# A change to a kernel

A Trainium2 kernel in Tile. Each change is traced through the code before it is run; then its result is given, and at the end why.

## The inputs

From the reference program:

~~~python
D_MODEL = 1024
BATCH = 1
SEQ = 512
DEPTH = 2
HEAD_DIM = 64
SB_HEADS = D_MODEL // HEAD_DIM
SW_Q_HEADS = D_MODEL // HEAD_DIM
SW_KV_HEADS = max(1, SW_Q_HEADS // 8)
SW_GROUP = SW_Q_HEADS // SW_KV_HEADS
SW_IN = (SW_Q_HEADS + 2 * SW_KV_HEADS) * HEAD_DIM
WINDOW = 128
BLOCK = 128
ROPE_THETA = 500000.0
ROT_DIM = HEAD_DIM // 4
D_FF = ((8 * D_MODEL // 3 + 255) // 256) * 256
N_MIXERS = 2
N_SB_LAYERS = (DEPTH + 1) // 2
N_SW_LAYERS = DEPTH // 2
EPS = 1e-6
DEPTH_2 = 1
CHUNK = 64
N_META = 16
N_PAD = CHUNK - N_META
SSD_EXPAND = 2
SSD_D_INNER = SSD_EXPAND * D_MODEL
SSD_HEAD_DIM = 64
SSD_N_HEADS = SSD_D_INNER // SSD_HEAD_DIM
SSD_N_GROUPS = 8
SSD_HEADS_PER_GROUP = SSD_N_HEADS // SSD_N_GROUPS
SSD_D_STATE = 128
SSD_CONV_W = 4
SSD_CONV_DIM = SSD_D_INNER + 2 * SSD_N_GROUPS * SSD_D_STATE
SC_WIDTH = D_MODEL
SC_CONV_W = 3
N_BRANCH = 2
PEER_HEADS = 8
PEER_N_KEYS = 128
PEER_N_EXPERTS = PEER_N_KEYS * PEER_N_KEYS
PEER_D_KEY = 256
PEER_TOPK = 16
def setup_inputs(seed=0):
    out = dict(first_inputs(seed))
    for name, value in second_inputs(seed + 1).items():
        if name != "x":
            out[name + "_2"] = value
    return out
def setup_inputs(seed=0):
    import zlib
    import numpy as np
    out = dict(_drawn_inputs(seed))
    spreads = {}
    factors = {'sw_q_gain': 7.105,
     'sw_k_gain': 7.379,
     'sw_sinks': 45.138,
     'ssd_conv_b_2': 5.909,
     'ssd_d_2': 16.78,
     'ssd_norm_2': 4.543,
     'ln_ffn_2': 3.38}
    for name, (base, spread) in spreads.items():
        noise = np.random.default_rng([zlib.crc32(name.encode()), seed]).standard_normal(out[name].shape)
        drawn = base * np.exp(spread * noise) if base else spread * noise
        out[name] = __import__('jax').numpy.asarray(drawn.astype(out[name].dtype))
    for name, factor in factors.items():
        out[name] = (out[name] * factor).astype(out[name].dtype)
    return out
~~~

## The kernel

This version passes the check below. Parts that the changes do not touch are left out, as marked.

~~~python
import math
from contextlib import ExitStack, contextmanager
import concourse.bass as bass
import numpy as np
import concourse.tile as tile
from concourse import mybir
F32 = mybir.dt.float32
F32R = mybir.dt.float32r
BF = mybir.dt.bfloat16
I32 = mybir.dt.int32
U32 = mybir.dt.uint32
AF = mybir.ActivationFunctionType
OP = mybir.AluOpType
# ... lines 14 to 17 left out
T = 512
# ... lines 19 to 22 left out
NM = 16
TM = T + NM
HM = TM // 2
def halves(a, like):
    return a.rearrange("p (a b) -> p a b", a=2) if len(like.shape) == 3 else a
class Kernel:
    def __init__(self, tc, ctx, ins, sections):
# ... lines 30 to 34 left out
        self.main = ctx.enter_context(tc.tile_pool(name="main", bufs=1))
        self.wp = ctx.enter_context(tc.tile_pool(name="wp", bufs=1))
        self.chunks = []
        for name, first, n in sections:
            for c in range(n):
                self.chunks.append((name, first + c))
        self.raw = {}
# ... lines 42 to 48 left out
        self.xm = [self.main.tile([128, TM], F32, name=f"x{k}", tag=f"x{k}") for k in range(KD)]
        self.x = [t[:, NM:] for t in self.xm]
        self.consts()
    def name(self, p):
        self.uid += 1
        return f"{p}_{self.uid}"
# ... lines 55 to 58 left out
    def consts(self):
        nc, m = self.nc, self.main
# ... lines 61 to 71 left out
        t = pool.tile([128, 1024], F32, name=f"raw{i}", tag="raw", bufs=3)
        src = self.ins[name]
        self.nc.sync.dma_start(t, src[c])
        self.raw[i] = t
    def conv_chunk(self):
# ... lines 77 to 80 left out
        if i < len(self.chunks):
            while self.n_dma <= min(i + self.RAW - 2, len(self.chunks) - 1):
                self.dma_chunk()
            hi = self.wp.tile([128, 1024], F32R, name=f"hi{i}", tag="hi", bufs=self.CV)
            lo = self.wp.tile([128, 1024], F32R, name=f"lo{i}", tag="lo", bufs=self.CV)
            self.nc.scalar.copy(hi, self.raw[i])
            self.cv[i] = (hi, lo)
        self.lower(i - 1)
        self.dma_chunk()
    def lower(self, i):
        if i in self.raw:
            hi, lo = self.cv[i]
            self.lo_engine.tensor_tensor(lo, self.raw.pop(i), hi.bitcast(F32), op=OP.subtract)
# ... lines 94 to 97 left out
    def take(self, name, n=1, ahead=True):
# ... lines 99 to 102 left out
        if o == 0:
            self.cv.pop(i - 2, None)
            if ahead:
                self.convert_ahead()
        hi, lo = self.cv[i]
        s = slice(o * 128, (o + n) * 128)
        return hi[:, s], lo[:, s]
    def mm3(self, out, a, b, start, stop):
        ah, al = a
        bh, bl = b
        mm = self.nc.tensor.matmul
        mm(out, ah, bh, start=start, stop=False)
        mm(out, ah, bl, start=False, stop=False)
        mm(out, al, bh, start=False, stop=stop)
    def split(self, pool, src, tag, bufs, n=T, lo_engine=None):
        hi = pool.tile([128, n], F32R, name=self.name("sh"), tag=tag + "h", bufs=bufs)
        lo = pool.tile([128, n], F32R, name=self.name("sl"), tag=tag + "l", bufs=bufs)
        self.nc.scalar.copy(hi, src)
        (lo_engine or self.nc.vector).tensor_tensor(lo, src, hi.bitcast(F32), op=OP.subtract)
        return hi, lo
    def norm_begin(self, gain, wide=False):
        self.xg = [None] * KD
        self.ngain = gain
        self.nacc = None
        self.wide = wide
    def norm_tile(self, k, squares=True):
        nc = self.nc
        n = TM if self.wide else T
        x = self.xm[k] if self.wide else self.x[k]
        g = self.ngain[:, k:k + 1]
        hi = self.main.tile([128, TM], F32R, name=self.name("xh"), tag=f"xh{k}")[:, :n]
        lo = self.main.tile([128, TM], F32R, name=self.name("xl"), tag=f"xl{k}")[:, :n]
        nc.scalar.activation(hi, x, AF.Copy, scale=g)
        nc.vector.scalar_tensor_tensor(lo, x, g, hi.bitcast(F32), op0=OP.mult, op1=OP.subtract)
        self.xg[k] = (hi, lo)
        if squares:
            self.norm_square(k, nc.gpsimd)
    def norm_square(self, k, engine):
        nc = self.nc
        n = TM if self.wide else T
        x = self.xm[k] if self.wide else self.x[k]
        first = self.nacc is None
        sq = self.main.tile([128, TM], F32, name=self.name("sq"), tag="nacc" if first else "sq", bufs=1 if first else 2)[:, :n]
        nc.scalar.activation(sq, x, AF.Square)
        if first:
            self.nacc = sq
        else:
            engine.tensor_tensor(self.nacc, self.nacc, sq, op=OP.add)
    def rsqrt_guess(self, ms, n, parts=128):
        nc = self.nc
        ln = self.main.tile([128, TM], F32, name=self.name("ln"), tag="sq", bufs=2)[:parts, :n]
        r0 = self.main.tile([128, TM], F32, name=self.name("r0"), tag="sq", bufs=2)[:parts, :n]
        self.table("natural_log_exp_and_others")
        nc.scalar.activation(halves(ln, ms), ms, AF.Ln, bias=self.eps[:parts])
        nc.scalar.activation(r0, ln, AF.Exp, scale=-0.5)
        return ln, r0
    def rsqrt_refine(self, pool, ms, n, tag, guess, bufs=1, parts=128):
        nc = self.nc
        ln, r0 = guess
        r = pool.tile([128, n], F32, name=self.name("r"), tag=tag, bufs=bufs)[:parts]
# ... lines 163 to 166 left out
    def rsqrt(self, pool, ms, n, tag, bufs=1, parts=128):
        return self.rsqrt_refine(pool, ms, n, tag, self.rsqrt_guess(ms, n, parts), bufs, parts)
    def norm_end(self, psum, tag, bufs=None):
        ms = psum.tile([128, T], F32, name=self.name("ms"), tag=tag, **({"bufs": bufs} if bufs else {}))
        self.nc.tensor.matmul(ms, self.ones, self.nacc, start=True, stop=True)
        self.rstd = self.rsqrt(self.main, ms, T, "rstd")
    def norm_end_in(self, ms):
        for i in range(2):
            self.nc.tensor.matmul(ms[:, i, :HM], self.ones, self.nacc[:, i * HM:i * HM + HM], start=True, stop=True)
        self.rstd = self.rsqrt(self.main, ms[:, :, :HM], TM, "rstd")
    def ffn(self, i, j, ahead, side=iter(()), late=False):
        nc, tc = self.nc, self.tc
        gu, dn = f"gu{i}{j}", f"dn{i}{j}"
        with tc.tile_pool(name=self.name("ffn"), bufs=1, reuse_waits="tile") as sb, \
                tc.tile_pool(name=self.name("ffnp"), bufs=2, space=PSUM, reuse_waits="tile") as ps:
            for half in range(2):
                act = []
                for f in range(FH):
                    pg = ps.tile([128, T], F32, name=self.name("pg"), tag="g")
                    pu = ps.tile([128, T], F32, name=self.name("pu"), tag="u")
                    for p in (pg, pu):
                        for k in range(KD):
                            self.mm3(p, self.take(gu), self.xg[k], k == 0, k == KD - 1)
                        if half == 0 and f == 0 and p is (pu if late else pg):
# ... lines 191 to 200 left out
                    act.append(self.split(sb, ru, f"act{f}", 1))
# ... lines 202 to 218 left out
class SB(Kernel):
    def consts(self):
        super().consts()
        nc, m = self.nc, self.main
        it = m.tile([128, TM], F32, name="it", tag="sq", bufs=2)[:, :128]
# ... lines 224 to 235 left out
        self.ntri = m.tile([128, 128], F32R, name="ntri")
        nc.vector.tensor_scalar(self.ntri, it, 0.0, -1.0, op0=OP.is_le, op1=OP.mult)
        self.nones = m.tile([128, 128], F32R, name="nones")
        nc.vector.tensor_scalar(self.nones, it, 0.0, -1.0, op0=OP.mult, op1=OP.add)
    def rstd_columns(self, ps, tag):
        nc = self.nc
        pc = ps.tile([128, 8], F32, name=self.name("pc"), tag=tag)
        for t in range(4):
            nc.tensor.matmul(pc[:, 2 * t:2 * t + 2], self.rstd[:, t * 128:(t + 1) * 128], self.e0,
                             start=True, stop=True)
        rcol = self.main.tile([128, 8], F32, name=self.name("rcol"), tag="rcol")
        nc.vector.tensor_copy(rcol, pc)
        return rcol
    ZOFF = (0, 512, 1024, 896)
    def sb_attention(self, ahead):
        nc, tc = self.nc, self.tc
        mm = nc.tensor.matmul
        with tc.tile_pool(name="sb", bufs=1, reuse_waits="tile") as sb, \
                tc.tile_pool(name="aps", bufs=1, space=PSUM, reuse_waits="tile") as ps:
# ... lines 255 to 266 stand in the diff
                        yield
                if held:
                    yield
# ... lines 270 to 278 stand in the diff
                    for to, src in ((rows, hi), (others, hi if j % 2 else lo)):
                        nc.sync.dma_start(both[to, e].bitcast(F32), src[rows].bitcast(F32))
                cur[j] = (both, lo)
                yield
            def vproj(c, banks=None):
                w = []
                def evac(u, p):
                    for e in range(2):
                        t = 2 * u + e
                        r = self.rcol[:, 2 * t:2 * t + 1]
                        to = vs[c, t] = sb.tile([128, 2, 4, 64], F32R, name=self.name("v"), tag=f"v{t}", bufs=2)
                        src = p[:, e * 256:e * 256 + 256].rearrange("p (a b d) -> p a b d", a=2, b=2)
                        nc.scalar.activation(to[:, :, 0::3], src, AF.Copy, scale=r)
                        for b in range(2):
# ... lines 293 to 299 stand in the diff
                        for e in range(2):
                            t = 2 * u + e
                            s = slice(t * 128, t * 128 + 128)
                            xh, xl = self.xg[k]
                            self.mm3(p[:, e * 256:e * 256 + 256], (xh[:, s], xl[:, s]), w[k],
                                     k == 0 and e == 0, k == KD - 1 and e == 1)
                        if k == 3:
                            if u:
                                self.convert_ahead()
                            yield
                    if banks is None:
                        evac(u, p)
                    yield
                if banks:
                    for u in range(2):
                        evac(u, banks[u])
                        yield
            PO = {}
# ... lines 318 to 324 stand in the diff
                        o = (d - 1) % 3 * 512
                        PO[d] = PO["z"][:, o:o + 512]
                for p in range(p0, p1):
                    self.mm3(PO[d], self.take("sbo"), (oh[p], ol[p]), p == 0, p == 7)
            Z, S, W, PV = {}, {}, {}, {}
            def cols(i):
# ... lines 331 to 341 stand in the diff
                mm(second, self.idb, self.mstrict2, start=False, stop=True)
                mm(z[:, 1024:1152], self.idb, self.mstrict, start=False, stop=True)
                zz = z[:, :1280]
                a = S[h] = sb.tile([128, 1280], F32, name=self.name("a"), tag="a", bufs=2)
                nc.scalar.activation(a, zz, AF.Abs)
                nc.scalar.activation(a, a, AF.Exp, scale=-1.0)
                nc.scalar.activation(a, a, AF.Ln, bias=1.0)
            def logs(h):
                a = S[h]
                nc.vector.scalar_tensor_tensor(a, Z[h][:, :1280], 0.0, a, op0=OP.max, op1=OP.add)
                sh = sb.tile([128, 1280], F32R, name=self.name("sh"), tag="sh", bufs=1)
# ... lines 353 to 369 stand in the diff
                    for n in range(2):
                        mm(z[:, c], self.ntri, S[h][0][n][:, c], start=False, stop=False, skip_group_check=True)
                    for n in range(2):
                        mm(z[:, c.start + 128:cols(i).stop], self.nones, S[h][i + 1][n], start=False, stop=n == 1,
                           skip_group_check=True)
                e = sb.tile([128, 1280], F32, name=self.name("e"), tag="a", bufs=2)
                nc.scalar.activation(e, z[:, :1280], AF.Exp)
                eh = sb.tile([128, 1280], F32R, name=self.name("eh"), tag="eh", bufs=1)
                nc.scalar.copy(eh, e)
                el = sb.tile([128, 1280], F32R, name=self.name("el"), tag="el", bufs=1)
                nc.gpsimd.tensor_tensor(el, e, eh.bitcast(F32), op=OP.subtract)
                W[h] = (eh, el)
            def values(h):
                p, odd = divmod(h, 2)
# ... lines 384 to 390 stand in the diff
                    for n in range(2):
                        mm(pv[:, i * 128:512], v, W[h][n][:, cols(i)], start=i == 0 and n == 0, stop=i == 3 and n == 1)
                nc.scalar.copy(oh[p][rows], pv[rows])
                lo = ol[p][rows]
                nc.vector.tensor_tensor(lo, pv[rows], oh[p][rows].bitcast(F32), op=OP.subtract)
                nc.vector.tensor_tensor(lo, pv[others], lo.bitcast(F32), op=OP.add)
            def filler():
                for n in SB_FILL:
                    yield from proj(n) if n < 16 else vproj(n - 16)
            first = three()
            at = [first[:, o:o + 512] for o in (0, 512, 1024)]
            q0, k0, v0, q1 = proj(0, None, True), proj(1, at[0], True), vproj(0, at[1:]), proj(2, three()[:, :512])
            for _ in range(2):
                next(q0)
            self.norm_end(ps, "pv")
            for _ in range(2):
                next(k0)
            self.rcol = self.rstd_columns(ps, "pv")
            next(q0)
# ... lines 410 to 418 left out
            parts = {"score": score, "logs": logs, "values": values, "cumsum": cumsum}
# ... lines 420 to 422 left out
            for s in range(18):
                for f, lag in SB_SLOT:
# ... lines 425 to 429 left out
                    elif 0 <= s - lag < 16:
                        parts[f]((s - lag) ^ 1)
# ... lines 432 to 437 left out
            for ds in ((0,), (1, 2, 3), (4, 5), (6,), (7,)):
# ... lines 439 to 441 left out
                for d in ds:
                    nc.vector.scalar_tensor_tensor(self.x[d], PO[d], 1.0, self.x[d], op0=OP.mult, op1=OP.add)
# ... lines 444 to 450 left out
def blocks(w, order):
    K, M = w.shape
# ... lines 453 to 464 left out
def sb_sections():
    out = [("sbqk", 0, 2), ("sbv", 0, 2), ("sbqk", 2, 1)]
    q = 3
    for n in SB_FILL:
        if n < 16:
            out.append(("sbqk", q, 1))
            q += 1
        else:
            out.append(("sbv", 2 * (n - 16), 2))
# ... lines 474 to 489 left out
def shape_constants():
# ... lines 491 to 503 left out
    parts = {"perm": perm, "blk64": blk, "m0": m0, "m1": m1, "freq": freq[:, None], "sgn": sgn[:, None]}
    at, cols = {}, []
    n = 0
    for name, v in parts.items():
        at[name] = slice(n, n + v.shape[1])
        n += v.shape[1]
        cols.append(v.astype(np.float32))
    return np.ascontiguousarray(np.concatenate(cols, 1)), at
class SW(SB):
    def rope_tables(self, sb):
# ... lines 514 to 529 left out
        for bits in (5, 13, 21, 29):
            c = math.floor(rest * 2 ** bits) / 2.0 ** bits
            cs.append(c)
            rest -= c
        cs.append(rest)
# ... lines 535 to 555 left out
    def sw_attention(self, ahead):
        nc, tc = self.nc, self.tc
        mm = nc.tensor.matmul
        with tc.tile_pool(name="sw", bufs=1, reuse_waits="tile") as sb:
# ... lines 560 to 564 left out
            with tc.tile_pool(name="swps", bufs=1, space=PSUM, reuse_waits="tile") as ps:
                st = {}
                def bank(tag, n=T, bufs=1):
                    return ps.tile([128, n], F32, name=self.name(tag), tag=tag, bufs=bufs)
                def proj(j):
                    p = bank("pj", bufs=2)
# ... lines 571 to 579 left out
                    if j != 1:
                        sq = sb.tile([128, T], F32, name=self.name("sq"), tag="qsq", bufs=2)
                        nc.scalar.activation(sq, q, AF.Square)
                        st["sq", j] = sq
                    yield
                def normed(j):
                    if not 0 <= j < 10:
                        return
                    ms = st["ms", j] = bank("mp")
                    mm(ms, self.c("blk64"), st["sq", j], start=True, stop=True)
# ... lines 590 to 612 left out
                def rope_end(j):
# ... lines 614 to 622 left out
                    hi, lo = self.split(sb, q, "qr", 1, lo_engine=nc.gpsimd)
                    both = sb.tile([128, 2, T], F32R, name=self.name("qb"), tag="qb", bufs=2)
                    for e in range(2):
                        rows = slice(64 * e, 64 * e + 64)
                        move(both[rows, e], hi[rows])
                        move(both[64 - 64 * e:128 - 64 * e, e], lo[rows])
                    st["r", j] = both
                def spread_keys():
                    st["kd"] = []
                    for g in range(2):
                        kh, kl = (sb.tile([128, T], F32R, name=f"k{n}{g}") for n in "hl")
                        own, other = slice(64 * g, 64 * g + 64), slice(64 - 64 * g, 128 - 64 * g)
                        k = st["r", 0][own]
                        nc.scalar.copy(kh[own], k)
                        nc.vector.tensor_tensor(kl[own], k, kh[own].bitcast(F32), op=OP.subtract)
                        move(kh[other], kh[own])
                        move(kl[other], kl[own])
                        st["kd"].append((kh, kl))
                def value_tokens():
                    p = bank("mp")
# ... lines 643 to 645 left out
                    nc.scalar.copy(vt, p)
                    st["vt"] = vt
                def score(h):
# ... lines 649 to 651 left out
                    z = [bank("sca"), bank("scb")]
                    both, (kh, kl) = st["r", j], st["kd"][h // 8]
                    for n in range(4):
                        k0 = max(n - 1, 0) * 128
                        t, k = slice(n * 128, n * 128 + 128), slice(k0, k0 + 256)
                        out = z[n // 2][:, n % 2 * 256:n % 2 * 256 + 256]
                        mm(out, both[:, h % 2, t], kl[:, k], start=True, stop=False)
                        mm(out, both[:, h % 2, t], kh[:, k], start=False, stop=True)
# ... lines 660 to 670 left out
                def scales(h):
# ... lines 672 to 676 left out
                    for n in range(4):
                        c = slice(0, 256 if n else 128)
                        nc.vector.tensor_scalar(s[:, n, c], s[:, n, c], den[:, n:n + 1], None, op0=OP.mult)
                def weights(h):
# ... lines 681 to 683 left out
                    pt = [bank("pta"), bank("ptb")]
# ... lines 685 to 689 left out
                    nc.scalar.copy(w[:, :512], pt[0])
                    nc.scalar.copy(w[:, 512:], pt[1][:, :384])
                    st["w", h] = w
                def values(h):
# ... lines 694 to 696 left out
                    if not odd:
                        st["o"] = bank("o")
                    g = h // 8
                    rows = slice(64 * odd, 64 * odd + 64)
                    o, w, vt = st["o"], st["w", h], st["vt"]
                    for t in (0, 2, 1, 3):
                        c = slice(t * 128, min(t * 128 + 256, 512))
                        mm(o[rows, c], vt[:, t * 128 + 64 * g:t * 128 + 64 * g + 64], w[:, 2 * t * 128:min(2 * t * 128 + 256, 896)],
# ... lines 705 to 707 left out
                PO = {}
                def out_part(d, p0, p1):
                    if d not in PO:
                        if d in (3, 4):
                            PO[d] = bank("sca" if d == 3 else "scb")
                        else:
                            PO[d] = bank("mp") if d in (2, 7) else bank("pj", bufs=2)
                    for p in range(p0, p1):
                        self.mm3(PO[d], self.take("swo"), (oh[p], ol[p]), p == 0, p == 7)
# ... lines 717 to 755 left out
                for ds in SW_LAST:
# ... lines 757 to 759 left out
                    for d in ds:
                        nc.vector.scalar_tensor_tensor(self.x[d], PO[d], 1.0, self.x[d], op0=OP.mult, op1=OP.add)
                        ahead(d)
    def split2(self, pool, src, name):
        hi = pool.tile([128, T], F32R, name=name + "h")
        lo = pool.tile([128, T], F32R, name=name + "l")
        self.nc.scalar.copy(hi, src)
        self.nc.vector.tensor_tensor(lo, src, hi.bitcast(F32), op=OP.subtract)
        return hi, lo
    def sw_setup(self, pool):
        a, self.at = shape_constants()
        self.cst = pool.tile([128, a.shape[1]], F32, name="cst")
# ... lines 772 to 785 left out
NG = 8
COLS = {}
_n = 0
for _name, _w in (("gains", 48), ("ln_mix", 8), ("ln_ffn", 8), ("convw", 128), ("convb", 32), ("d", 16), ("normg", 16),
                  ("scw", 24), ("qkg", 2)):
    COLS[_name] = slice(_n, _n + _w)
    _n += _w
NCOLS = _n
STARTS = (0, 16, 144, 272, 400)
ENDS = (16, 144, 272, 400, 528)
PLAN = [
    [("scores",), ("rows",), ("means",)],
# ... lines 798 to 813 left out
def merged(main, filler):
    for n in main:
# ... lines 816 to 821 left out
class Mix(SW):
    def load_cols(self):
        self.cols = self.main.tile([128, NCOLS], F32, name="cols")
        self.nc.sync.dma_start(self.cols, self.ins["cols"])
    def col(self, name, i=None, n=1):
        c = self.cols[:, COLS[name]]
        return c if i is None else c[:, i:i + n]
    def mix(self, ahead):
        nc, tc = self.nc, self.tc
        mm = nc.tensor.matmul
        v = nc.vector
        with ExitStack() as ctx:
            sb = ctx.enter_context(tc.tile_pool(name="mix", bufs=1, reuse_waits="tile"))
            ps = ctx.enter_context(tc.tile_pool(name="mixps", bufs=1, space=PSUM, reuse_waits="tile"))
            def tile(tag, n, bufs=1, dt=F32):
                return sb.tile([128, n], dt, name=self.name(tag), tag=tag, bufs=bufs)
            def wide():
                return ps.tile([128, 2, 512], F32, name=self.name("pj"), tag="pj", bufs=2)
            def bank(tag="m", bufs=3):
                return ps.tile([128, T], F32, name=self.name(tag), tag=tag, bufs=bufs)
# ... lines 842 to 845 left out
            def project(section, is_wide, evac):
                p = wide()
                for k in range(KD):
# ... lines 849 to 851 left out
                    if is_wide:
                        for i in range(2):
                            s = slice(i * HM, i * HM + HM)
# ... lines 855 to 857 left out
                    if k == 3:
                        while late:
                            late.pop(0)()
# ... lines 861 to 869 left out
            ah = sb.tile([128, TM], F32R, name="ah")
            al = sb.tile([128, TM], F32R, name="al")
# ... lines 872 to 878 left out
            with ExitStack() as ssd_ctx:
                ss = ssd_ctx.enter_context(tc.tile_pool(name="ssd", bufs=1, reuse_waits="tile"))
                def stile(tag, n, bufs=1, dt=F32, parts=128):
                    return ss.tile([parts, n], dt, name=self.name(tag), tag=tag, bufs=bufs)
# ... lines 883 to 891 left out
                xpad = [stile(f"xpad{i}", TM + 3) for i in range(2)]
# ... lines 893 to 895 left out
                def proj_group(g):
                    G[g] = {}
                    def conv(which, ct, bufs):
                        def evac(p):
                            t = xpad[ct % 2]
                            scaled(t[:, 3:], p, True)
                            c = stile("x" + which, TM, bufs)
                            w = self.col("convw", 4 * ct, 4)
                            nc.scalar.activation(c, t[:, 3:], AF.Identity, scale=w[:, 3:4], bias=self.col("convb", ct))
                            def taps():
                                for k in range(3):
                                    v.scalar_tensor_tensor(c, t[:, 2 - k:TM + 2 - k], w[:, 2 - k:3 - k], c,
                                                           op0=OP.mult, op1=OP.add)
                                G[g][which] = c
                            late.append(taps)
# ... lines 911 to 923 left out
                def out_group(g):
                    for d in range(0, KD, 2):
# ... lines 926 to 930 left out
                        if g == 0:
                            nc.scalar.copy(out, po)
# ... lines 933 to 935 left out
                def scan(g):
                    d = G[g]
                    B, C, X, Z = d["b"], d["c"], (d["0"], d["1"]), (d["z0"], d["z1"])
                    M, CS, Y, post_in = {}, {}, {}, []
                    xdt, xde, S = {}, {}, {}
                    bt, cb = stile("bt", T), stile("cb", T)
                    def rows_of_b():
                        m = bank()
# ... lines 944 to 946 left out
                        nc.scalar.copy(bt[:NM, :128], m[:NM, :128])
                        nc.scalar.copy(bt[:, 128:], m[:, 128:])
                    def scores():
                        m = bank()
                        for c in range(1, 5):
                            t = slice(STARTS[c], ENDS[c])
                            mm(m[:, c * 128 - 128:c * 128], B[:, t], C[:, t], start=True, stop=True)
                        nc.scalar.copy(cb, m)
                    def steps_of(c, q, r):
                        return dcol[:r, c, q, 4 * g:4 * g + 4][:, :, None].to_broadcast([r, 4, 64])
                    def rows_of_x(*cs):
                        m = bank()
# ... lines 959 to 972 left out
                    def states(*cs):
                        m = bank()
                        for j, c in enumerate(cs):
                            r = ENDS[c] - STARTS[c]
                            mm(m[:, j * 256:j * 256 + 256], bt[:r, c * 128:c * 128 + 128], xde[c], start=True, stop=True)
                        for j, c in enumerate(cs):
                            new = stile(f"st{c}", 256)
                            src = m[:, j * 256:j * 256 + 256]
                            if c == 0:
                                nc.scalar.copy(new, src)
                            else:
                                old = S[c].rearrange("p (h q) -> p h q", h=4)
# ... lines 985 to 987 left out
                            S[c + 1] = new
                    def decay(r):
                        h = 4 * g + r
                        m = bank()
                        for i, a in enumerate((ah, al)):
                            mm(m, sel[:, h:h + 1].to_broadcast([128, 128]), a[:, NM:], start=i == 0, stop=i == 1)
# ... lines 994 to 996 left out
                        rows = slice(64 * odd, 64 * odd + 64)
                        nc.scalar.activation(CS[i][rows], m[rows], AF.Exp)
                        q = stile("M", T, 2)
                        for c in range(1, 5):
                            s = slice(c * 128 - 128, c * 128)
                            v.scalar_tensor_tensor(q[:, s], m[:, s], dcol[:, c, 2, h:h + 1], smask,
                                                   op0=OP.subtract, op1=OP.min)
# ... lines 1004 to 1008 left out
                    def product(r):
                        i, odd = divmod(r, 2)
                        if not odd:
                            Y[i] = bank("y", 1)
                        rows = slice(64 * odd, 64 * odd + 64)
                        hs = slice(64 * r, 64 * r + 64)
                        for c in range(1, 5):
                            out = Y[i][rows, c * 128 - 128:c * 128]
                            s = slice(c * 128 - 128, c * 128)
                            mm(out, xdt[c][:, hs], M[r][:, s], start=True, stop=True)
                    def earlier(i):
                        m = bank()
                        for c in range(1, 5):
                            s = slice(c * 128 - 128, c * 128)
                            mm(m[:, s], S[c][:, 128 * i:128 * i + 128], C[:, STARTS[c]:ENDS[c]], start=True, stop=True)
                        v.tensor_tensor(CS[i], CS[i], m, op=OP.mult)
                    def post(i):
# ... lines 1026 to 1029 left out
                        sq = self.main.tile([128, TM], F32, name=self.name("sq"), tag="sq", bufs=2)[:, :T]
                        nc.scalar.activation(sq, y, AF.Square)
                        post_in.append((y, sq))
# ... lines 1033 to 1039 left out
                    parts = {"rows": rows_of_b, "scores": scores, "x": rows_of_x, "states": states, "decay": decay,
# ... lines 1041 to 1043 left out
                    for step in PLAN:
                        for f, *args in step:
                            parts[f](*args)
# ... lines 1047 to 1052 left out
                def square_means(g):
                    m = G[g]["ms"] = bank()
                    for i in range(2):
                        mm(m, ones256, G[g]["post"][i][1], start=i == 0, stop=i == 1)
                    G[g]["guess"] = self.rsqrt_guess(m, T)
                def normed(g):
# ... lines 1059 to 1064 left out
                    for i in range(2):
                        y = d["post"][i][0]
                        hi = stile(f"yyh{i}", T, dt=F32R)
                        lo = stile(f"yyl{i}", T, dt=F32R)
                        nc.scalar.copy(hi, y)
                        nc.gpsimd.tensor_tensor(lo, y, hi.bitcast(F32), op=OP.subtract)
                        d["y"].append((hi, lo))
# ... lines 1072 to 1074 left out
                steps = self.scan_steps(wide, bank, ah[:32], al[:32], dcol, elb, ones1)
# ... lines 1076 to 1080 left out
                while late:
                    late.pop(0)()
# ... lines 1083 to 1087 left out
                for g in range(NG):
                    parts = [proj_group(g + 1) if g + 1 < NG else take_n(sc_gen, 12)]
                    if g:
                        parts.append(out_group(g - 1))
                    merged(scan(g), chain(*parts))
# ... lines 1093 to 1099 left out
            sb = ctx.enter_context(tc.tile_pool(name="mix2", bufs=1, reuse_waits="tile"))
            self.sc_tile = lambda tag, n: tile("sc" + tag, n, 1)
            for i in range(3, KD):
                ysc3.append((tile(f"yscH{i}", T, dt=F32R), tile(f"yscL{i}", T, dt=F32R)))
            for _ in sc_gen:
                pass
            while late:
                late.pop(0)()
            self.lo_engine = v
            mg = []
            for d in range(KD):
                gates = []
                for i in range(2):
                    def evac(p):
# ... lines 1114 to 1116 left out
                        gates.append(t)
                    for _ in project("scg", False, evac):
                        pass
                po = bank()
# ... lines 1121 to 1125 left out
                mg.append(self.split(sb, gates[0], f"mg{d}", 1))
            self.table_now = None
            for d in range(KD):
                po = bank()
# ... lines 1130 to 1133 left out
    def scan_steps(self, wide, bank, ah, al, dcol, elb, ones1):
        nc, tc = self.nc, self.tc
        mm, v = nc.tensor.matmul, nc.vector
        with tc.tile_pool(name="dts", bufs=1, reuse_waits="tile") as ds:
# ... lines 1138 to 1144 left out
            new = lambda n: ds.tile([32, TM], F32, name=n)
# ... lines 1146 to 1151 left out
            nc.scalar.copy(wh, wd)
            v.tensor_tensor(wl, wd, wh.bitcast(F32), op=OP.subtract)
            self.norm_end_in(ms)
            p = [bank() for _ in range(2)]
            for k in range(KD):
                xh, xl = self.xg[k]
                for i in range(2):
                    s = slice(i * HM, i * HM + HM)
                    self.mm3(p[i][:32, :HM], (wh[:, k], wl[:, k]), (xh[:, s], xl[:, s]), k == 0, k == KD - 1)
            yield
            for i in range(2):
                s = slice(i * HM, i * HM + HM)
# ... lines 1164 to 1174 left out
            nc.scalar.copy(ah, ac)
            yield
            v.tensor_tensor(al, ac, ah.bitcast(F32), op=OP.subtract)
# ... lines 1178 to 1185 left out
            m = bank()
# ... lines 1187 to 1192 left out
            m = bank()
            mm(m[:, :160], ones1[:32], ed.rearrange("p a b -> p (a b)"), start=True, stop=True)
            v.tensor_copy(elb, m[:, :160].rearrange("p (a b) -> p a b", a=5))
    def short_conv(self, project, scaled, late, ysc):
# ... lines 1197 to 1199 left out
        for i in range(KD):
            t = {}
            def keep(name, w):
                def evac(p):
                    t[name] = self.sc_tile(name, TM if w else T)
# ... lines 1205 to 1214 left out
            def finish(p):
                keep("b", False)(p)
                v.tensor_tensor(a, a, t["b"], op=OP.mult)
                hi, lo = ysc[i]
# ... lines 1219 to 1249 left out
def pack_cols(norm_gains, ln_mix, ln_ffn, conv_w, conv_b, d_skip, normg, sc_w, qg, kg):
# ... lines 1251 to 1254 left out
    parts = [tiles(norm_gains, 1), tiles(ln_mix, 1), tiles(ln_ffn, 1), tiles(conv_w, 4), tiles(conv_b, 1),
# ... lines 1256 to 1261 left out
TD = T - G0
ROWS = 5
NH = 16
class Peer(Mix):
    def peer(self, out):
        nc, tc = self.nc, self.tc
        mm = nc.tensor.matmul
        v = nc.vector
        with ExitStack() as ctx:
# ... lines 1271 to 1273 left out
            keep = ctx.enter_context(tc.tile_pool(name="peer", bufs=1, reuse_waits="tile"))
# ... lines 1275 to 1278 left out
            rows = keep.tile([128, 128], U32, name="rows")
# ... lines 1280 to 1286 left out
            def bank(tag):
                return ps.tile([128, T], F32, name=self.name(tag), tag=tag, bufs=3)
# ... lines 1289 to 1311 left out
            def key_scores(m, q):
# ... lines 1313 to 1318 left out
                for t in range(4):
                    waiting.append((sv[t][:, m], si[t][:, m], s[:, t * 128:t * 128 + 128], 128))
            def some_top16(n):
                top16([waiting.pop(0) for _ in range(min(n, len(waiting)))])
# ... lines 1323 to 1328 left out
            def turn(k, first):
# ... lines 1330 to 1355 left out
            for k in range(KD):
                hi = self.main.tile([128, TM], F32R, name=self.name("xh"), tag=f"xh{k}")[:, :TD]
                lo = self.main.tile([128, TM], F32R, name=self.name("xl"), tag=f"xl{k}")[:, :TD]
# ... lines 1359 to 1363 left out
            def experts():
                held = []
# ... lines 1366 to 1475 left out
            def gates():
                route.close()
                late["hp"] = ctx.enter_context(tc.tile_pool(name="stay", bufs=1, reuse_waits="tile"))
                with tc.tile_pool(name="gates", bufs=2, reuse_waits="tile") as gp:
# ... lines 1480 to 1555 left out
            def second_phase():
# ... lines 1557 to 1561 left out
                late["bp"] = self.more = ctx.enter_context(tc.tile_pool(name="phaseb", bufs=4, reuse_waits="tile"))
# ... lines 1563 to 1595 left out
            def prepare(n):
# ... lines 1597 to 1602 left out
                hi = bp.tile([128, TD], F32R, name=self.name("ah"), tag="ah", bufs=3)
                lo = bp.tile([128, TD], F32R, name=self.name("al"), tag="al", bufs=3)
# ... lines 1605 to 1647 left out
            def finished(t, parts):
                ms = fin.tile([128, 6], F32, name=self.name("ms"), tag="ms", bufs=2)
                sq = [self.main.tile([128, TM], F32, name=self.name("sqf"), tag=f"xl{2 * t + i}")[:, :T] for i in range(2)]
# ... lines 1651 to 1688 left out
def pack_peer(w_q, keys, u, vv):
# ... lines 1690 to 1694 left out
    pv = np.ascontiguousarray(np.asarray(vv).reshape(128, 128, 1024).transpose(1, 0, 2))
# ... lines 1696 to 1704 left out
def body(tc, ins, out):
    with ExitStack() as ctx:
# ... lines 1707 to 1733 left out
        with tc.tile_pool(name="sws", bufs=1, reuse_waits="tile") as sws:
            k.sw_setup(sws)
            with tc.tile_pool(name="ropes", bufs=1, reuse_waits="tile") as ropes:
# ... lines 1737 to 1762 left out
    arrays, aps = {}, {}
# ... lines 1764 to 1766 left out
        aps[n] = nc.dram_tensor(f"in_{n}_dram", v.shape, mybir.dt.from_np(v.dtype), kind="ExternalInput").ap()
# ... lines 1768 to 1772 left out
~~~

## The check

Each version is built for the chip and then run in the instruction-level simulator with its race detector on. The run must end, and the outputs must be finite and agree with the reference within bounds. A version can fail by a data race, a semaphore race, a deadlock, NaN or inf, wrong values, a read of memory that it has not written, or a refusal by the build. The simulator fills memory that was never written with NaN and refuses most reads of bytes that still belong to an earlier tile. Tile gives a tile its slot at its first write; tiles of one tag take their slots in the order in which the code first writes them, while other ready work may be reordered; a deadlock over slots is found when the kernel is built.

## Change 1, to the kernel above

~~~diff
--- before.py
+++ after.py
@@ -255,12 +255,20 @@
             vs = {}
             oh, ol = [None] * 8, [None] * 8
             cur = {}
-            def bank(tag):
+            kz = [[sb.tile([128, T], F32R, name=f"kz{i}{e}") for e in range(2)] for i in range(2)]
+            for i in range(2):
+                for e in range(2):
+                    others = slice(64 - 64 * e, 128 - 64 * e)
+                    nc.gpsimd.tensor_scalar(kz[i][e][others], self.x[0][others], 0.0, None, op0=OP.mult)
+            free, turn = ["pj", "pv"], [1]
+            def bank():
+                turn[0] += 1
+                tag = free[turn[0] % len(free)]
                 return ps.tile([128, T], F32, name=self.name(tag), tag=tag)
             def three():
                 return ps.tile([128, 1536], F32, name=self.name("z"), tag="z", bufs=2)
             def proj(j, p=None, held=False):
-                p = bank("pj") if p is None else p
+                p = bank() if p is None else p
                 for k in range(KD):
                     self.mm3(p, self.take("sbqk"), self.xg[k], k == 0, k == KD - 1)
                     if k == 3:
@@ -270,9 +278,15 @@
                 q = self.main.tile([128, TM], F32, name=self.name("q"), tag="sq", bufs=2)[:, :T]
                 nc.vector.scalar_tensor_tensor(q, p, 1.0 if j % 2 else 0.125, self.rstd, op0=OP.mult, op1=OP.mult)
                 hi = sb.tile([128, T], F32R, name=self.name("qh"), tag="qh", bufs=1)
-                lo = sb.tile([128, T], F32R, name=self.name("ql"), tag="kl" if j % 2 else "ql", bufs=1 + j % 2)
                 nc.scalar.copy(hi, q)
-                nc.vector.tensor_tensor(lo, q, hi.bitcast(F32), op=OP.subtract)
+                if j % 2:
+                    lo = kz[j // 2 % 2]
+                    for e in range(2):
+                        rows = slice(64 * e, 64 * e + 64)
+                        nc.vector.tensor_tensor(lo[e][rows], q[rows], hi[rows].bitcast(F32), op=OP.subtract)
+                else:
+                    lo = self.main.tile([128, TM], F32R, name=self.name("ql"), tag="sq", bufs=2)[:, :T]
+                    nc.vector.tensor_tensor(lo, q, hi.bitcast(F32), op=OP.subtract)
                 both = sb.tile([128, 2, T], F32R, name=self.name("qb"), tag="kb" if j % 2 else "qb", bufs=2)
                 for e in range(2):
                     rows, others = slice(64 * e, 64 * e + 64), slice(64 - 64 * e, 128 - 64 * e)
@@ -293,7 +307,7 @@
                             nc.vector.scalar_tensor_tensor(to[:, :, 1 + b], src[:, :, b], r,
                                                            to[:, :, 3 * b].bitcast(F32), op0=OP.mult, op1=OP.subtract)
                 for u in range(2):
-                    p = bank("pj") if banks is None else banks[u]
+                    p = bank() if banks is None else banks[u]
                     for k in range(KD):
                         if u == 0:
                             w.append(self.take("sbv", 2, ahead=k < 4))
@@ -318,7 +332,12 @@
             def out_part(d, p0, p1):
                 if d not in PO:
                     if d in (0, 6, 7):
-                        PO[d] = bank("pv" if d == 7 else "pj")
+                        if d == 6:
+                            free[:] = [PO["held"], free[0]]
+                            turn[0] = 1
+                        PO[d] = bank()
+                        if d == 0:
+                            PO["held"] = free.pop(turn[0] % 2)
                     else:
                         if d in (1, 4):
                             PO["z"] = three()
@@ -331,11 +350,10 @@
                 return slice(self.ZOFF[i], self.ZOFF[i] + 512 - 128 * i)
             def score(h):
                 z = Z[h] = three()
-                rows = slice((h % 2) * 64, (h % 2) * 64 + 64)
                 (qs, _), (ks, kl) = cur[h // 2 * 2], cur[h // 2 * 2 + 1]
                 for i in range(4):
                     s, t = slice(i * 128, i * 128 + 128), slice(i * 128, 512)
-                    mm(z[:, cols(i)], kl[rows, s], qs[rows, h % 2, t], start=i < 3, stop=False)
+                    mm(z[:, cols(i)], kl[h % 2][:, s], qs[:, h % 2, t], start=i < 3, stop=False)
                     mm(z[:, cols(i)], ks[:, h % 2, s], qs[:, h % 2, t], start=False, stop=False)
                 mm(z[:, :128], self.idb, self.mstrict, start=False, stop=True)
                 second = z[:, 512:1024].rearrange("p (a b) -> p a b", b=128)[:, 0::3]
@@ -353,17 +371,17 @@
                 nc.vector.tensor_copy(sh, a)
                 sl = sb.tile([128, 1280], F32R, name=self.name("sl"), tag="sl", bufs=1)
                 nc.vector.tensor_tensor(sl, a, sh.bitcast(F32), op=OP.subtract)
-                u = sb.tile([128, 640], F32, name=self.name("u"), tag="u", bufs=1)
-                add = nc.gpsimd.tensor_tensor
-                nc.gpsimd.tensor_copy(u[:, :128], a[:, 1024:1152])
-                add(u[:, 128:256], a[:, 1152:1280], a[:, 896:1024], op=OP.add)
-                nc.gpsimd.tensor_copy(u[:, 256:384], a[:, 512:640])
-                add(u[:, 384:640], a[:, 640:896], u[:, :256], op=OP.add)
-                uh = sb.tile([128, 640], F32R, name=self.name("uh"), tag="uh", bufs=1)
-                nc.vector.tensor_copy(uh, u)
-                ul = sb.tile([128, 640], F32R, name=self.name("ul"), tag="ul", bufs=1)
-                add(ul, u, uh.bitcast(F32), op=OP.subtract)
-                S[h] = (sh, sl), (uh[:, 256:640], ul[:, 256:640]), (uh[:, :256], ul[:, :256]), (sh[:, 896:1024], sl[:, 896:1024])
+                add = nc.vector.tensor_tensor
+                add(a[:, 1152:1280], a[:, 1152:1280], a[:, 896:1024], op=OP.add)
+                add(a[:, 640:896], a[:, 640:896], a[:, 1024:1280], op=OP.add)
+                parts = []
+                for c, uh in ((slice(512, 896), self.main.tile([128, TM], F32R, name=self.name("uh"), tag="nacc")[:, :384]),
+                              (slice(1024, 1280), sb.tile([128, 256], F32R, name=self.name("uh"), tag="uh", bufs=1))):
+                    nc.vector.tensor_copy(uh, a[:, c])
+                    ul = sb.tile([128, uh.shape[1]], F32R, name=self.name("ul"), tag=f"ul{len(parts)}", bufs=1)
+                    nc.gpsimd.tensor_tensor(ul, a[:, c], uh.bitcast(F32), op=OP.subtract)
+                    parts.append((uh, ul))
+                S[h] = (sh, sl), *parts, (sh[:, 896:1024], sl[:, 896:1024])
             def cumsum(h):
                 z = Z[h]
                 for i, c in enumerate((slice(0, 512), slice(512, 1024), slice(1024, 1280))):
@@ -384,7 +402,7 @@
                 if h ^ 1 not in PV:
                     oh[p] = sb.tile([128, T], F32R, name=f"oh{p}")
                     ol[p] = sb.tile([128, T], F32R, name=f"ol{p}")
-                pv = PV[h] = bank("pv")
+                pv = PV[h] = bank()
                 rows, others = slice(64 * odd, 64 * odd + 64), slice(64 - 64 * odd, 128 - 64 * odd)
                 for i in range(4):
                     v = vs[h // 4, i][:, p % 2, 2 * odd:2 * odd + 2].rearrange("p a b -> p (a b)")
~~~

### Trace

1. Hunks in order.
 - Hunk 1: adds four `kz` tiles [128,512] F32R in pool `sb`, zeroes one partition half of each, and makes `bank()` rotate PSUM tags "pj" and "pv".
 - Hunk 2: the key low part goes to `kz[j // 2 % 2]`; the query low part moves to `main` tag "sq".
 - Hunk 3: `vproj` uses `bank()`.
 - Hunk 4: `out_part` takes one tag out of `free` for d=0 and restores it at d=6.
 - Hunk 5: the low-key matmul contracts over 128 partitions instead of 64.
 - Hunk 6: the suffix sums are done in place in `a`; high parts go to `main` "nacc" and `sb` "uh", low parts to "ul0" and "ul1".
 - Hunk 7: `values` uses `bank()`.

2. Are all bytes of `kz` written before the matmul reads 128 rows? For e=0, `others` = 64:128, zeroed by `nc.gpsimd.tensor_scalar(kz[i][e][others], ...)`; the subtract writes `rows` = 0:64. For e=1 the halves swap. Input and output are both SBUF, which GpSimd may access, and both start on the same partition. `self.x[0]` holds the layer input that the norm already used, so x times 0.0 is a finite zero. The two halves together cover the tile.

3. Is the wider product still the same sum? The DMA loop puts `hi[rows]` in `both[rows, e]` and, for a query, `lo[rows]` in `both[others, e]`. So `kl[h % 2][:, s]` against `qs[:, h % 2, t]` gives k_lo·q_hi over `rows` plus 0·q_lo over `others`. q_lo is finite. That equals the old 64-row product. For odd j, `(others, hi if j % 2 else lo)` picks `hi`, so a list in `lo` is never indexed with `rows` there. `cur[j] = (both, lo)` hands the list to `score`, which indexes it with h % 2.

4. Can pair p+2 overwrite `kz` while pair p is still to be scored? Pair 0 uses `kz[0]`, pair 1 `kz[1]`, pair 2 `kz[0]`, pair 7 `kz[1]`. The old "kl" had two slots and "kb" still has two; with a score of pair p written after the evacuation of pair p+2, that evacuation would have asked for a slot still held. The scores likely precede it in the code, and then Tile orders the vector write behind those reads. The zero half is never rewritten.

5. Do `q` and the query's `lo` fit in "sq" with two slots? First writes run q0, lo0, q1, q2, lo2, and so on. `q` is read by the `hi` copy and one subtract (two half subtracts for a key), `lo` by two DMAs; no yield lies between their first write and last read. `ln` and `r0` of `norm_end` are written before q0's evacuation, which comes at the third `next(q0)`, and `rstd` comes out of them beforehand. No tile of the tag waits on a later one. The slice `[:, :T]` takes row indexing, and `bitcast` as `hi[:, :n]` does in `norm_tile`.

6. Is the in-place sum equal to the old `u`? Columns: block 1 is 512:896, block 2 is 1024:1280, block 3 is 896:1024. Old `u[:, 128:256]` was a[1152:1280]+a[896:1024]; now that lands in a[1152:1280]. Old `u[:, 384:640]` was a[640:896] plus `u[:, :256]`; now a[640:896] adds a[1024:1280] after its update. The parts are 384 and 256 wide, as before. `sh` and `sl` are taken from `a` earlier in the code, so they hold the unsummed logs; the overwrite is a tracked write after read. Cumsum targets are 128:512 (384), 640:896 (256), 1152:1280 (128): widths agree with S[h][1], [2], [3].

7. Is "nacc" free for `uh`? The norm's accumulator is last read by the matmul in `norm_end`, emitted before the slots loop; the next accumulator comes through `ahead(d)` after the x updates, behind the last cumsum. Between heads, `uh` had one slot before too, so one slot is no tighter. F32 and F32R have the same size. Both tiles of the tuple get slots only at the copy. `len(parts)` yields tags ul0 then ul1, with fixed widths 384 and 256.

8. Space: out go kl 4 KiB, ql 2, u, uh, ul 7.5; in come kz 8, uh 1, ul0 1.5, ul1 1. The pool shrinks by 2 KiB. PSUM stays at 6 banks for "z" plus "pj" and "pv".

9. Can the rotation hand out a bank still in use? q0 brings turn to 2, tag "pj"; `norm_end` and `rstd_columns` name "pv" directly and are consumed at once. A filler projection holds its bank only across the yield at k == 3. A `values` call in that gap takes the other tag, and evacuates without a yield. Two `values` calls in one gap would land on the held tag; lines 425-429, which place the filler steps, are left out. Even then the `values` matmuls wait for that slot, while the projection's remaining matmuls and evacuation do not depend on `values` for their data, but would have to be issued ahead of them for that wait to end. No cycle shows in the printed lines, and slots protect the data.

10. Does `free` stay consistent? At d=0 `bank()` picks `free[turn % 2]` and `free.pop(turn[0] % 2)` removes that same tag; afterwards `turn % 1` is 0, the other tag. At d=6 the list becomes [held, other], turn 1 goes to 2, index 0: held, whose occupant PO[0] is read by the x update of `(0,)`. d=7 gives turn 3, index 1: the other tag, last used by `values`. No tag is doubled. The single-tag phase matches the old "pv" for `values`.

11. PSUM flags in `score`: i=0, 1, 2 start banks 0, 1, 2; i=3 at column 896 has no start and finds cleared bits after i=1. The Trainium skill's PSUM page says a start clears the whole bank's bits, and 128 output partitions cover all quadrants as before. Nothing moved there. In `values`, the start at i=0 covers the full 512 columns of whichever bank is drawn.

12. Operand rules: half-tile vector subtracts have both inputs and the output at partition 0 or 64, so no mixed quadrants, the hazard the Trainium skill's VectorE page warns of. GpSimd touches only SBUF.

13. Weighing: no certain fault appears. The riskiest new access is the 128-row read of `kl[h % 2][:, s]`, closed by the zeroing line for `others` plus the subtract for `rows`. The residual risk is a slot cycle between `values` and a half-done projection in unseen slot order. The forecast is a pass.

Verdict before the run: it passes the check (chance of passing: 86 in 100).

### Result

The version passed the check. It also gave the right result on a Trainium2 chip.

## Why change 1 passed

A near version deadlocked:

~~~text
DeadlockException: Deadlock detected!
Tile raw71_2591 (needed by I-2592, InstDMACopy from kernel.py::74) is waiting for a slot of tag 'raw' of pool 'wp' (bufs=3); all of that tag's slots are held by raw68_2454, raw69_2493, raw70_2550.
Tile ms_206_2576 (needed by I-2577, InstMatmult from kernel.py::171) is waiting for a slot of tag 'pv' of pool 'aps' (bufs=1); all of that tag's slots are held by pv_205_2545.
If the tiles on a line above must be live at the same time, raise bufs= for their tag or give some of them another tag.
  line 1786, in kernel: with tile.TileContext(nc) as tc:
~~~

From that version to this one:

~~~diff
--- before.py
+++ after.py
@@ -261,5 +261,5 @@
                     others = slice(64 - 64 * e, 128 - 64 * e)
                     nc.gpsimd.tensor_scalar(kz[i][e][others], self.x[0][others], 0.0, None, op0=OP.mult)
-            free, turn = ["pj", "pv"], [0]
+            free, turn = ["pj", "pv"], [1]
             def bank():
                 turn[0] += 1
@@ -279,4 +279,5 @@
                 nc.vector.scalar_tensor_tensor(q, p, 1.0 if j % 2 else 0.125, self.rstd, op0=OP.mult, op1=OP.mult)
                 hi = sb.tile([128, T], F32R, name=self.name("qh"), tag="qh", bufs=1)
+                nc.scalar.copy(hi, q)
                 if j % 2:
                     lo = kz[j // 2 % 2]
~~~

The place most easily broken is the first call of `bank()`. `q0` is `proj(0, None, True)`, so it draws its PSUM bank there, and it is suspended until the third `next(q0)`. Meanwhile `self.norm_end(ps, "pv")` asks for tag "pv" by name, and that tag has one slot.

With `turn` = `[1]`, the first call raises it to 2, and `free[2 % 2]` is "pj". `ms` then finds "pv" free, `rstd` is formed, and `q0` evacuates. `k0`, `v0` and `q1` receive their banks as arguments, so no other rotating call comes before the norm.

The near version differs in two lines. It also lacks `nc.scalar.copy(hi, q)`, so the subtracts and DMAs read an `hi` that nothing wrote; that is a separate fault, which the message does not name. The line that makes the deadlock is `free, turn = ["pj", "pv"], [0]`. There the first call gives 1, so `q0` takes "pv". The message shows this: `ms_206_2576` waits for tag 'pv', held by `pv_205_2545`. Only `bank()` names a tile of this pool `pv_…`, and the one call of it before `norm_end` is `q0`'s, so the holder is `q0`'s bank; the consecutive names 205 and 206 agree. That bank is released only after the evacuation, which multiplies by `self.rstd`, which needs `ms`. The cycle is closed. The waiting `raw71_2591` is likely a follow-on stall.

The deciding rule, that a slot stays held until its tile's last reader, comes from the code and the message. The near version gave no program for a chip; this version was right on one.

The trace in hindsight. Step 9 decided it: "q0 brings turn to 2, tag "pj"", with `norm_end` naming "pv" directly. It recounts correctly, but the step does not say that the other parity closes a cycle through `self.rstd`; step 13 ranked `kz` as the riskiest access instead.

The space sum recounts: 13.5 KiB out, 11.5 KiB in.

Step 9's ordering of fillers against `values` rested on left-out lines, and on a reissue that no printed line shows. Steps 4 and 7 lean on unprinted slot order and `ahead` calls. In step 10 the tag left after `free.pop` depends on a call count not printed. The pass settles the slot-cycle doubt for the build. The correct chip result shows that run only.

To carry over. When a fixed PSUM tag is replaced by a rotation, compute the tag of each tile still held when another allocation names a tag outright, and check that the holder's release does not depend on that allocation.
